# A change to a kernel

A Trainium2 kernel in Tile. Each change is traced through the code before it is run; then its result is given, and at the end why.

## The inputs

From the reference program:

~~~python
D_MODEL = 1024
BATCH = 1
SEQ = 512
DEPTH = 2
N_META = 16
D_MIX = D_MODEL
D_CONV = D_MIX // 2
CONV_WIDTH = 31
N_HEADS = 8
HEAD_DIM = 64
D_ATTN = N_HEADS * HEAD_DIM
N_IDX_HEADS = 8
IDX_DIM = 64
TOPK_MAX = 256
ROPE_THETA = 10000.0
Q_BLOCK = 64
POS_BLOCK = 128
LN_EPS = 1e-5
IDX_SCALE = IDX_DIM ** -0.5
IDX_W_SCALE = N_IDX_HEADS ** -0.5
DEEPNORM_ALPHA = (2.0 * DEPTH) ** 0.25
DEEPNORM_BETA = (8.0 * DEPTH) ** -0.25
IN_SIZES = [D_CONV, D_CONV, D_CONV, D_ATTN, D_ATTN, D_ATTN, D_ATTN,
            N_IDX_HEADS * IDX_DIM, IDX_DIM, N_IDX_HEADS]
D_IN = sum(IN_SIZES)
IN_SPLITS = [sum(IN_SIZES[:i + 1]) for i in range(len(IN_SIZES) - 1)]
DEPTH_2 = 1
ATT_HEADS = 8
ATT_KV_HEADS = 2
ATT_HEAD_DIM = 64
ATT_GROUP = ATT_HEADS // ATT_KV_HEADS
ATT_Q_DIM = ATT_HEADS * ATT_HEAD_DIM
ATT_KV_DIM = ATT_KV_HEADS * ATT_HEAD_DIM
WINDOW = 128
ATT_BLOCK = 128
ROPE_DIM = ATT_HEAD_DIM // 4
ROPE_THETA_2 = 500000.0
GLA_HEADS = 4
GLA_KEY_DIM = D_MODEL // 2
EPS = 1e-6
def setup_inputs(seed=0):
    out = dict(first_inputs(seed))
    for name, value in second_inputs(seed + 1).items():
        if name != "x":
            out[name + "_2"] = value
    return out
def setup_inputs(seed=0):
    import zlib
    import numpy as np
    out = dict(_drawn_inputs(seed))
    spreads = {}
    factors = {'conv_b': 8.0,
     'conv_ln_g': 8.0,
     'conv_ln_b': 8.0,
     'post_ln_g': 2.948,
     'post_ln_b': 2.848,
     'attn_sink_2': 64.0,
     'norm_ple_2': 10.952,
     'gla_gate_up_fwd_2': 4.27,
     'gla_gate_bias_fwd_2': 2.753,
     'gla_gate_up_bwd_2': 5.565,
     'gla_gate_bias_bwd_2': 2.76,
     'gla_norm_2': 4.999,
     'norm_ffn_2': 3.688}
    for name, (base, spread) in spreads.items():
        noise = np.random.default_rng([zlib.crc32(name.encode()), seed]).standard_normal(out[name].shape)
        drawn = base * np.exp(spread * noise) if base else spread * noise
        out[name] = __import__('jax').numpy.asarray(drawn.astype(out[name].dtype))
    for name, factor in factors.items():
        out[name] = (out[name] * factor).astype(out[name].dtype)
    return out
~~~

## The kernel

This version passes the check below. Parts that the changes do not touch are left out, as marked.

~~~python
import contextlib
import itertools
import math
import numpy as np
import concourse.bass as bass
import concourse.tile as tile
from concourse import mybir
F32 = mybir.dt.float32
F32R = mybir.dt.float32r
I32 = mybir.dt.int32
U32 = mybir.dt.uint32
BF16 = mybir.dt.bfloat16
AF = mybir.ActivationFunctionType
ALU = mybir.AluOpType
AX = mybir.AxisListType
PSUM = bass.MemoryType.PSUM
DRAM = bass.MemoryType.DRAM
D = 1024
S = 512
NM = 16
L = S + NM
KT = D // 128
W31 = 31
PAD = W31
CQ = 4
ALPHA = 4.0 ** 0.25
TOPK = min(256, L // 4)
BIG = 1e30
NEG_MARK = -3e38
WCOL = dict(a=0, g=512, zc=1024, q=1536, k=2048, v=2560, za=3072, qi=3584, kiwi=4096)
def constants():
# ... lines 32 to 35 left out
    cosT = np.cos(ang).astype(f).T[r % 32]
    sinT = np.sin(ang).astype(f).T[r % 32] * np.where((r % 64) < 32, -1, 1).astype(f)[:, None]
    p = np.arange(128)[:, None]
    c = np.arange(128)[None, :]
    fill = np.zeros((128, L), f)
    fill[:, L - 128:] = np.where(c <= p, 0.0, -BIG)
    base = np.eye(128, dtype=f)
    c1 = np.concatenate([cosT, sinT, fill, fill - f(BIG)], 1)
    rr = r % 64
    inv2 = (f(500000.0) ** (-np.arange(0, 16, 2, dtype=f) / f(16))).astype(f)
    invc = np.where(rr < 16, inv2[rr % 8], 0).astype(f)
    sgn = np.where(rr < 8, -1, 1).astype(f)
    perm = np.zeros((128, 128), f)
    for m in range(128):
        if m % 64 < 8:
            perm[m + 8, m] = 1
        elif m % 64 < 16:
            perm[m - 8, m] = 1
    same = (p // 64) == (c // 64)
    tri_f = np.where(same & (p <= c), 1.0 / 16, 0).astype(f)
    tri_b = np.where(same & (p >= c), 1.0 / 16, 0).astype(f)
    after = np.where(p > c, 1, 0).astype(f)
    wm = np.concatenate([np.where(c >= p, 0, -BIG), np.zeros((128, 128)), np.where(c <= p, 0, -BIG)], 1)
    c2 = np.concatenate([perm, tri_f, tri_b, after, wm, invc[:, None], sgn[:, None]], 1)
    c3 = np.concatenate([np.tile(np.arange(512), (128, 1)), 128 * np.arange(4)[None, :] + p], 1)
    return dict(c_base=base.astype(f), c_1=np.ascontiguousarray(c1, dtype=f), c_2=np.ascontiguousarray(c2, dtype=f),
                c_3=np.ascontiguousarray(c3, dtype=f))
class Net:
    def __init__(self, tc, I, out, dbg=None, upto=99):
        self.tc, self.nc, self.I, self.out, self.dbg = tc, tc.nc, I, out, dbg
        self.upto = upto
        self.bgq = []
        self.plan = [
            (('w', 'topk', 'tail', 'idx', 'proj', 'conv', 'att', 'ag', 'rest', 'fill'),
             ('ag0', 'idx', 'q', 'k', 'sc', 'ag3', 'v', 'cp3', 'ag1', 'ag2', 'cp2', 'topk', 'zc', 'att', 'za'),
             (2, 0, 1, 3),
             (2, 3, 1, 0),
             (0, 1,)),
            (('w', 'tail', 'idx', 'conv', 'proj', 'att', 'ag', 'topk', 'rest', 'fill'),
             ('idx', 'q', 'k', 'sc', 'ag2', 'v', 'cp2', 'ag3', 'ag0', 'cp3', 'ag1', 'cp1', 'topk', 'att', 'za', 'zc'),
             (2, 0, 1, 3),
             (2, 3, 1, 0),
             (0,)),
        ]
        self.order2 = ('w', 'crit', 'att', 'gla', 'main', 'late', 'fill')
        self.gn0, self.apull, self.gpull, self.ng = 2, 3, (1, 0, 2, 1), 0
        self.early = ("qk", "qk", "u", "szc", "cv", "qi", "xl", "xl", "parts", "v", "c1", "sm", "sm", "one", "raw", "raw", "raw", "hw", "hl")
        self.last = ("raw", "u", "szc", "qi")
        self.cycle = ("qk", "qk", "u", "szc", "cv", "qi", "xl", "xl", "v", "sm", "sm", "one", "raw", "raw", "raw", "hw", "hl")
        self.piece = 264
        self.swap = True
        self.stack = True
        self.sqsum, self.sqe, self.xlp = 'v', 'AAAAAAAA', ()
        self.pairs2 = False
        self.pairs, self.spare = False, None
        self.cur = None
        self.pos = 0
    def levels(self, *names):
        base = max([self.tc.cur_priority] + list(getattr(self, "prio", {}).values()))
        self.prio = {n: base + 20000 * k for k, n in enumerate(names)}
        self.cur = None
    @contextlib.contextmanager
    def lvl(self, name):
        old = self.cur
        self.go(name)
        yield
        self.go(old)
    def go(self, name):
        if self.cur is not None:
            self.prio[self.cur] = self.tc.cur_priority
        self.tc.cur_priority = self.prio[name]
        self.cur = name
    def sb(self, shape, name, tag=None, bufs=None, dt=F32):
        kw = {}
        if bufs is not None:
            kw["bufs"] = bufs
        return self.pool.tile(shape, dt, name=name, tag=tag or name, **kw)
    def ps(self, shape, name="s", tag="s", bufs=4):
        return self.psum.tile(shape, F32, name=name, tag=tag, bufs=bufs)
    def dump(self, name, ap):
        if self.dbg is not None and name in self.dbg:
            self.nc.sync.dma_start(self.dbg[name], ap)
    def bg(self, n):
        for _ in range(min(n, len(self.bgq) - self.pos)):
            f = self.bgq[self.pos]
            self.pos += 1
            f()
    def load_w(self, w2d, c0, n, kt=KT, half=False):
        with self.lvl("w"):
            raw = self.sb([128, kt, n], "raw", bufs=3)
            if half == "heads":
                for p in range(2):
                    self.nc.sync.dma_start(raw[64 * p:64 * p + 64], w2d[64 * kt * p:64 * kt * (p + 1), c0:c0 + n].rearrange("(x d) c -> d x c", x=kt))
                return raw
            wv = w2d.rearrange("(t p) c -> p t c", p=128)[:, :, c0:c0 + n]
            if half:
                self.nc.sync.dma_start(raw[:, 0:kt // 2], wv[:, kt // 2:])
                self.nc.sync.dma_start(raw[:, kt // 2:], wv[:, 0:kt // 2])
# ... lines 134 to 136 left out
    def split_w(self, raw_view, kt=KT, m=128):
        nc = self.nc
        with self.lvl("w"):
            wh = self.sb([128, kt, m], "wh", bufs=3, dt=F32R)
            wl = self.sb([128, kt, m], "wl", bufs=3, dt=F32R)
            nc.scalar.copy(wh, raw_view)
            nc.vector.tensor_sub(wl, raw_view, wh.bitcast(F32))
        return wh, wl
    def proj(self, w, m, x, kt, segs):
        nc = self.nc
        wh, wl = w
        xh, xl = x
        n = segs[0][1] - segs[0][0]
        if len(segs) > 1 or not self.pairs:
            ps = self.ps([128, len(segs), 512], "pp", "pp", 2)
        elif self.spare is not None:
            ps, self.spare = self.spare, None
        else:
            two = self.ps([128, 2, 512], "pp", "pp", 2)
            ps, self.spare = two[:, 0:1], two[:, 1:2]
        for t in range(kt):
# ... lines 158 to 165 left out
        return ps[:, :, :n]
    def proj_tiles(self, w2d, c0, ncol, x, kt, segs, half=False):
        for cc in range(0, ncol, 256):
            n = min(256, ncol - cc)
            raw = self.load_w(w2d, c0 + cc, n, kt, half)
            for k in range(0, n, 128):
                w = self.split_w(raw[:, :, k:k + 128], kt)
                yield (cc + k) // 128, self.proj(w, 128, x, kt, segs)
    def hilo(self, hi, lo, src):
        self.nc.scalar.copy(hi, src)
        self.nc.vector.tensor_sub(lo, src, hi.bitcast(F32))
    def transposes_to(self, xh, xl, col, src, rows=128):
        nc = self.nc
        for g in range(2):
            ps = self.ps([128, 4, 128], "tp")
            for k in range(4):
                e = 4 * g + k
                nc.tensor.transpose(ps[:, k, :rows], src[:rows, e * 128:(e + 1) * 128], self.ident[:rows, :rows])
            sl = (slice(None), slice(4 * g, 4 * g + 4), slice(col, col + rows))
            self.hilo(xh[sl], xl[sl], ps[:, :, :rows])
    def rope(self, ps, out, cos, sin, rows=128):
        nc = self.nc
        ns, n = ps.shape[1], ps.shape[2]
        v = lambda t: t.rearrange("p (s n) -> p s n", s=ns)
        sw = self.sb([128, ns * n], "sw", "pT", 4)
        for a, b in ((0, 32), (32, 0), (64, 96), (96, 64)):
            if a < rows:
                nc.scalar.copy(v(sw)[a:a + 32], ps[b:b + 32])
        nc.vector.tensor_mul(v(out)[:rows], ps[:rows], v(cos)[:rows])
        nc.vector.tensor_mul(sw[:rows], sw[:rows], sin[:rows])
        nc.vector.tensor_add(out[:rows], out[:rows], sw[:rows])
    def pair(self, out, k):
        nc = self.nc
        nc.vector.memset(out, 0.0)
        for p in range(2):
            a = slice(64 * p, 64 * p + 64)
            nc.scalar.copy(out[a, p], k[a])
    def halves(self, name, q):
        nc = self.nc
        t = self.sb([128, 2, 4, 128], name, "ya", 2, dt=F32R)
        for p in range(2):
            a, b = slice(64 * p, 64 * p + 64), slice(64 - 64 * p, 128 - 64 * p)
            nc.scalar.copy(t[a, p], q[a])
            nc.vector.tensor_sub(t[b, p], q[a], t[a, p].bitcast(F32))
        return t
    def dots(self, out, qs, p, x, kh, kl):
        nc = self.nc
        nc.tensor.matmul(out, qs[:, p, x, :], kh, start=True, stop=False)
        nc.tensor.matmul(out, qs[:, p, x, :], kl, start=False, stop=True)
    def meta_scores(self, name, tag, keys, q, func):
        pm = self.ps([128, S], "psm")
        self.burst([((pm[32 * x:32 * x + 32, :], keys[x].rearrange("p a m -> p (a m)"), q(x)), dict(start=True, stop=True)) for x in range(4)])
        t = self.sb([128, S], name, tag)
        self.nc.scalar.activation(t, pm, func)
        return t
    def burst(self, products, claim=None):
# ... lines 222 to 224 left out
        for args, kw in products:
            if first is None:
                first = self.nc.tensor.matmul(*args, **kw)
                if claim is not None:
                    self.tc.add_manual_dep(first.ins, claim.ins.name, mybir.DependencyInfo(mybir.DependencyClass.NoSync, mybir.DependencyReason.DATA),
# ... lines 230 to 233 left out
    def silu2(self, out, x, tmp):
        nc = self.nc
        nc.scalar.activation(tmp, x, AF.Tanh, scale=0.5)
        nc.vector.scalar_tensor_tensor(out, tmp, 1.0, x, op0=ALU.add, op1=ALU.mult)
    def rstd(self, out, var, eps):
        nc = self.nc
        nc.vector.tensor_scalar(out, var, eps, None, op0=ALU.add)
        nc.scalar.activation(out, out, AF.Sqrt)
        nc.vector.reciprocal(out, out)
    def layer(self, l):
        nc, I = self.nc, self.I
        w_in, w_out = I["w_in"][l], I["w_out"][l]
        hT = self.hT
        q0 = 0 if l == 0 else NM
        T = L - q0
        fsegs = ((0, 264), (264, 528))
        qsegs = fsegs if q0 == 0 else ((NM, L),)
        ns = len(qsegs)
        C, SN = self.c1[:, 0, :], self.c1[:, 1, :]
        seg = lambda t: t.rearrange("p (s n) -> p s n", s=ns)
        fseg = lambda t: t.rearrange("p (s n) -> p s n", s=2)
        order, seq, tseq, sseq, pconv = self.plan[l]
# ... lines 256 to 265 left out
        cvec = self.sb([128, 4, 34], "cvec")
# ... lines 267 to 278 left out
        cv = self.sb([128, 4, T], "cv")
        nc.vector.memset(u[:, :, :PAD], 0.0)
        prod = []
        def conv_tap(c, j):
            src = u[:, c, j + 1 + q0:j + 1 + q0 + T]
            if not prod:
                prod.append(self.sb([128, 2, L], "prod", "zM"))
            pr = prod[0][:, j % 2, :T] if j else cv[:, c, :]
            nc.scalar.activation(pr, src, AF.Identity, scale=taps[:, c, j + 1:j + 2], bias=0.0 if j else cvec[:, c, 31:32])
            if j:
                nc.gpsimd.tensor_tensor(cv[:, c, :], cv[:, c, :], pr, op=ALU.add)
        ready = {}
        def conv_operands(c):
# ... lines 292 to 301 left out
            ud = self.dram.tile([128, PAD + L], F32, name=f"ud{l}{c}")
# ... lines 303 to 309 left out
            ready[c] = w, us
        def conv_products(c):
            self.go("proj")
            n = T // 2
            w, us = ready.pop(c)
            ps = self.ps([128, 2, 512], "pp", "pp", 2)
            for k in range(2):
                products = []
                for e in range(8):
                    for g in (3, 2, 1, 0):
                        x0 = CQ * e + n * k
                        products.append(((ps[32 * g:32 * g + 32, k, :n], w[:, g, e, :], us[g][:, x0:x0 + n]),
                                         dict(start=e == 0, stop=e == 7, skip_group_check=True)))
                self.burst(products)
            nc.scalar.activation(cv[:, c, :].rearrange("p (k n) -> p k n", k=2), ps[:, :, :n], AF.Identity, scale=1.0, bias=cvec[:, c, 31:32])
        def p_ag(c):
            self.go("ag" if c in pconv else "proj")
            ps = []
            for n in ("a", "g"):
                raw = self.load_w(w_in, WCOL[n] + 128 * c, 128)
                ps.append(self.proj(self.split_w(raw), 128, hT, KT, fsegs))
            th = self.sb([128, L], "th", "rl", 3)
            nc.scalar.activation(fseg(th), ps[1], AF.Tanh, scale=0.5)
            nc.vector.scalar_tensor_tensor(fseg(u[:, c, PAD:]), fseg(th), 1.0, ps[0], op0=ALU.add, op1=ALU.mult)
            if c not in pconv:
                conv_operands(c)
                return
            self.go("conv")
            for j in range(W31):
                conv_tap(c, j)
# ... lines 340 to 342 left out
        ws = self.sb([128, 4, 8], "ws")
        qiT = self.sb([128, 4, S], "qiT", "qi")
        def p_idx():
            self.go("idx")
            raw = self.load_w(w_in, WCOL["kiwi"], 72)
# ... lines 348 to 364 left out
        def scores(i):
# ... lines 366 to 383 left out
                    rl = self.sb([128, hb, mw], "rl", bufs=3)
# ... lines 385 to 391 left out
            if i == 3:
                self.dump(f"sc{l}", acc)
        def topk(i):
            acc = accs[i]
            w = NM + 128 * (i + 1)
            m8 = self.sb([128, 8], "m8", bufs=4)
            for r in range((TOPK + 4) // 8):
                nc.vector.max(m8, acc)
                nc.vector.match_replace(acc, m8, acc, NEG_MARK)
            nc.vector.tensor_scalar(acc[:, :w], acc[:, :w], NEG_MARK / 2, BIG, op0=ALU.is_le, op1=ALU.mult)
            nc.vector.tensor_add(acc[:, :w], acc[:, :w], self.c1[:, 3, L - w:])
# ... lines 403 to 408 left out
            m8 = self.sb([128, 8], "m8", bufs=4)
# ... lines 410 to 426 left out
        turned = {}
        def p_scores():
            self.go("idx")
            turned["index"] = self.meta_scores("mTi", "up", [kib] * 4, lambda x: qiT[:, x, :], AF.Relu)
            self.pull(self.steps(*[scores(i) for i in sseq]), 100)
        def p_topk():
            self.go("topk")
            for i in tseq:
                (topk_short if i == 0 else topk)(i)
# ... lines 436 to 439 left out
        kmb = self.sb([128, 4, 2, NM], "kmb")
        def p_k():
            self.go("proj")
            for e, ps in self.proj_tiles(w_in, WCOL["k"], 512, hT, KT, fsegs):
                self.rope(ps, kT[:, e, :], C, SN)
                self.pair(kmb[:, e], kT[:, e, 0:NM])
        def p_q():
            self.go("proj")
            for e, ps in self.proj_tiles(w_in, WCOL["q"], 512, hT, KT, qsegs):
                self.rope(ps, qT[:, e, :T], C[:, q0:], SN[:, q0:])
        def p_v():
            self.go("proj")
            nc.vector.memset(vM, 0.0)
# ... lines 453 to 461 left out
                pt = self.ps([128, 4, 128], "tp")
# ... lines 463 to 468 left out
        def gated(col, r, src):
            if not gate_ready:
                rows_out.append((col, r, src))
                return
            sza = gate_ready[0]
            if r is None:
                dst = sza[:, :, col:col + 128]
                nc.vector.tensor_mul(dst, src.rearrange("p (x q) -> p x q", x=4), dst)
                return
            pt = self.ps([128, 4, 128], "tp")
            for k in range(4):
                nc.tensor.transpose(pt[:, k, :r], src[:r, k * 128:(k + 1) * 128], self.ident[:r, :r])
            nc.vector.tensor_mul(sza[:, :, col:col + r], pt[:, :, :r], sza[:, :, col:col + r])
        def normalise(po, ssum, rows, dst):
            rs = self.sb([128, 8], "rs", bufs=2)
            nc.vector.reciprocal(rs[:rows], ssum[:rows])
            nc.vector.tensor_scalar(rs[:rows], rs[:rows], 0.5, None, op0=ALU.mult)
            nc.vector.tensor_tensor(dst.rearrange("p (h d) -> p h d", h=8), po[:rows], rs[:rows, :, None].to_broadcast([rows, 8, 64]),
                                    op=ALU.mult)
# ... lines 488 to 510 left out
        def attn(i):
# ... lines 512 to 514 left out
            acc = accs[i]
            col = NM + 128 * i - q0
            qc = slice(col, col + 128)
            pm = self.ps([128, 8, NM], "psm")
            nc.tensor.transpose(pm.rearrange("p h k -> p (h k)"), turned["att"][:, 128 * i:128 * i + 128], self.ident)
            mx = self.sb([128, 8], "mx", bufs=2)
            mi = self.sb([128, 8], "mi", bufs=2)
# ... lines 522 to 528 left out
            def pv(x0, sms):
                n = hb * (i + 1)
                pTs = []
                for p in range(2):
                    pt = self.ps([128, 4, 128], "tp")
                    for x in range(hb):
                        for j in range(i + 1):
                            nc.tensor.transpose(pt[:, x * (i + 1) + j, :], sms[p][:, x, 128 * j:128 * (j + 1)], self.ident)
                    pTs.append(self.sb([128, 4, 128], "pT", bufs=4))
                    nc.scalar.copy(pTs[p][:, :n], pt[:, :n])
                products = []
                for x in range(hb):
                    for j in range(i + 1):
                        for p in (1, 0):
                            h = 2 * (x0 + x) + p
                            products.append(((po[64 * p:64 * p + 64, x0 + x, :], v[:, j, h * 64:(h + 1) * 64], pTs[p][:, x * (i + 1) + j, :]),
                                             dict(start=first[p], stop=False, skip_group_check=True)))
                            first[p] = False
                self.burst(products)
            pend = []
            for x0 in range(0, 4, hb):
# ... lines 550 to 553 left out
                for x in range(hb):
                    for p in (1, 0):
                        b = slice(64 * p, 64 * p + 64)
                        pairs.append(((pss[p][:, x, :], qT[b, x0 + x, qc], kT[b, x0 + x, NM:w]), dict(start=True, stop=True)))
                self.burst(pairs, pss[0][0:1, 0, 0:1])
                sms = []
                for p in range(2):
# ... lines 561 to 567 left out
                    for x in range(hb):
                        h = 2 * (x0 + x) + p
                        nc.scalar.activation(sm[:, x, :], sm[:, x, :], AF.Exp, bias=mx[:, h:h + 1], scale=0.125,
                                             accum_out=ssum[:, h:h + 1])
                    sms.append(sm)
                pend.append((x0, sms))
                yield
                while len(pend) > 1:
# ... lines 576 to 583 left out
            yield
            pt = self.ps([128, 128], "tp")
            nc.tensor.transpose(pt, smm.rearrange("p h k -> p (h k)"), self.ident)
            pT = self.sb([128, 128], "pT", bufs=4)
            nc.scalar.copy(pT, pt)
            for x in range(4):
                nc.tensor.matmul(po[:, x, :], vM[:, 128 * x:128 * x + 128], pT, start=False, stop=True, skip_group_check=True)
            rs = self.sb([128, 8], "rs", bufs=2)
            nc.vector.reciprocal(rs, ssum)
            nc.vector.tensor_scalar(rs, rs, 0.5, None, op0=ALU.mult)
            pr = self.ps([128, 4, 128], "tp")
            self.burst([((pr[64 * (h % 2):64 * (h % 2) + 64, h // 2, :], rs[:, h:h + 1].to_broadcast([128, 64]), self.ident),
                         dict(start=h < 2, stop=True, skip_group_check=True)) for h in range(8)])
            dst = yas[i // 2][:, i % 2, :]
            nc.scalar.copy(dst, pr.rearrange("p x q -> p (x q)"))
            nc.vector.tensor_mul(dst, dst, po.rearrange("p x q -> p (x q)"))
            gated(col, None, dst)
            yield
        szc = []
        def p_att():
            self.go("att")
            yas.extend(self.sb([128, 2, 512], "yas", "ya", 2) for _ in range(2))
            turned["att"] = self.meta_scores("mTa", "kiT", [kmb[:, x] for x in range(4)], lambda x: qT[:, x, NM - q0:L - q0], AF.Copy)
            gens = ([attn_meta()] if l == 0 else []) + [attn(i) for i in tseq]
            self.pull(self.steps(*gens), 1000)
        def p_za():
            self.go("rest")
            sza = self.sb([128, 4, T], "sza", "qi")
            gate_ready.append(sza)
            for e, ps in self.proj_tiles(w_in, WCOL["za"], 512, hT, KT, qsegs):
                tmp = self.sb([128, T], "th", "rl", 3)
                self.silu2(seg(sza[:, e, :]), ps, seg(tmp))
        def p_zc():
            self.go("rest")
            szc.append(self.sb([128, 4, T], "szc"))
            for e, ps in self.proj_tiles(w_in, WCOL["zc"], 512, hT, KT, qsegs):
                tmp = self.sb([128, T], "th", "rl", 3)
                self.silu2(seg(szc[0][:, e, :]), ps, seg(tmp))
        phases = dict(cp0=lambda: conv_products(0), cp1=lambda: conv_products(1), cp2=lambda: conv_products(2), cp3=lambda: conv_products(3), ag0=lambda: p_ag(0), ag1=lambda: p_ag(1), ag2=lambda: p_ag(2), ag3=lambda: p_ag(3), idx=p_idx, sc=p_scores, topk=p_topk, k=p_k, q=p_q, v=p_v, att=p_att, za=p_za, zc=p_zc)
        for n in seq:
            phases[n]()
        self.go("tail")
        clast = int([n for n in seq if n.startswith("ag")][-1][2])
        tw = 88 if T == L else 128
        nt = T // tw
        cst = self.sb([128, nt, 6], "cst", "ws")
        cmv = self.sb([128, nt, 2], "cmv")
        csc = self.sb([128, nt, 2], "csc")
        xt = []
        warm = self.sb([128, 1], "warm")
        nc.scalar.activation(warm, cv[:, clast, 0:1], AF.Abs)
        nc.scalar.activation(warm, warm, AF.Sqrt)
        for t in range(nt):
            ps = self.ps([128, 512], "tp")
            for c in range(4):
                nc.tensor.transpose(ps[:tw, c * 128:(c + 1) * 128], cv[:, c, t * tw:(t + 1) * tw], self.ident)
            x = self.sb([128, 512], "xct", "pT" if t < 4 else "rl", 4 if t < 4 else 3)
            nc.scalar.copy(x[:tw], ps[:tw])
            nc.vector.bn_stats(cst[:tw, t, :], ps[:tw])
            nc.vector.bn_aggr(cmv[:tw, t, :], cst[:tw, t, :])
            xt.append(x)
        self.rstd(csc[:tw, :, 0], cmv[:tw, :, 1], 1e-5)
        nc.scalar.activation(warm[:tw], csc[:tw, 0, 0:1], AF.Silu)
        nc.vector.scalar_tensor_tensor(csc[:tw, :, 1], cmv[:tw, :, 0], -1.0, csc[:tw, :, 0], op0=ALU.mult, op1=ALU.mult)
        for t in range(nt):
            if t % 2 == 0:
                nc.vector.tensor_scalar(xt[t][:tw], xt[t][:tw], csc[:tw, t, 0:1], csc[:tw, t, 1:2], op0=ALU.mult, op1=ALU.add)
            else:
                nc.scalar.activation(xt[t][:tw], xt[t][:tw], AF.Identity, scale=csc[:tw, t, 0:1], bias=csc[:tw, t, 1:2])
        for r in rows_out:
            gated(*r)
        sza = gate_ready[0]
        ya = [self.sb([128, 4, T], n, "sm", 2, dt=F32R) for n in ("yah", "yal")]
        for k in range(4):
            self.hilo(ya[0][:, k, :], ya[1][:, k, :], sza[:, k, :])
        yc = [self.sb([128, 4, T], n, t, dt=F32R) for n, t in (("ych", "u"), ("ycl", "szc"))]
        per = nt // ns
        for c in range(4):
            th = self.sb([128, T], "th", "rl", 3)
            for s in range(ns):
                pr = self.ps([128, per * tw], "tp")
                for t in range(per):
                    nc.tensor.transpose(pr[:, t * tw:(t + 1) * tw], xt[s * per + t][:tw, c * 128:(c + 1) * 128], self.ident[:tw, :tw])
                nc.scalar.activation(seg(th)[:, s, :], pr, AF.Silu, scale=cvec[:, c, 32:33], bias=cvec[:, c, 33:34])
            nc.vector.scalar_tensor_tensor(cv[:, c, :], th, 0.5, szc[0][:, c, :], op0=ALU.mult, op1=ALU.mult)
            self.hilo(yc[0][:, c, :], yc[1][:, c, :], cv[:, c, :])
        y = tuple((lambda t, k=k: ya[k][:, t, :] if t < 4 else yc[k][:, t - 4, :]) for k in range(2))
        z = self.sb([128, 4, D], "z", "qk")
        st = self.sb([128, 4, 8, 6], "st")
        if l == 0:
            zM = self.sb([NM, D], "zM")
            stM = self.sb([NM, 8, 6], "stM", "up")
        for e, ps in self.proj_tiles(w_out, 0, D, y, KT, fsegs if q0 == 0 else ((0, S),), half=True):
            ot = self.sb([128, T], "ot", "rl", 3)
            for k in range(2):
                nc.vector.scalar_tensor_tensor(seg(ot), seg(hT[k][:, e, q0:].bitcast(F32)), ALPHA, ps if k == 0 else seg(ot),
                                               op0=ALU.mult, op1=ALU.add)
            ec = slice(e * 128, (e + 1) * 128)
            pt = self.ps([128, 4, 128], "tp")
            for i in range(4):
                c0 = NM - q0 + 128 * i
                nc.tensor.transpose(pt[:, i, :], ot[:, c0:c0 + 128], self.ident)
            nc.scalar.copy(z[:, :, ec], pt)
            for i in range(4):
                nc.vector.bn_stats(st[:, i, e, :], z[:, i, ec])
            if l == 0:
                pm = self.ps([NM, 128], "pm")
                nc.tensor.transpose(pm, ot[:, 0:NM], self.ident)
                nc.scalar.copy(zM[:, ec], pm)
                nc.vector.bn_stats(stM[:, e, :], zM[:, ec])
        hot = self.ps([128, 128], "hot")
        for k in range(12 if l == 0 else 8):
            nc.tensor.matmul(hot, ot[:, 0:128], ot[:, T - 128:T], start=True, stop=True)
        mv = self.sb([128, 5, 2], "mv")
        sc = self.sb([128, 5, 2], "sc")
        nc.vector.memset(mv, 1.0)
        for i in range(4):
            nc.vector.bn_aggr(mv[:, i, :], st[:, i])
        if l == 0:
            nc.vector.bn_aggr(mv[:NM, 4, :], stM)
        self.rstd(sc[:, :, 0], mv[:, :, 1], 1e-5)
        nc.vector.scalar_tensor_tensor(sc[:, :, 1], mv[:, :, 0], -1.0, sc[:, :, 0], op0=ALU.mult, op1=ALU.mult)
        if l == 0:
            nc.vector.tensor_scalar(zM, zM, sc[:NM, 4, 0:1], sc[:NM, 4, 1:2], op0=ALU.mult, op1=ALU.add)
        for k in range(2):
            kc = slice(512 * k, 512 * k + 512)
            for i in range(4):
                if i % 2 == 0:
                    nc.vector.tensor_scalar(z[:, i, kc], z[:, i, kc], sc[:, i, 0:1], sc[:, i, 1:2], op0=ALU.mult, op1=ALU.add)
                else:
                    nc.scalar.activation(z[:, i, kc], z[:, i, kc], AF.Identity, scale=sc[:, i, 0:1], bias=sc[:, i, 1:2])
        if l == 0:
            self.new_hT()
# ... lines 717 to 725 left out
            nc.vector.tensor_tensor(tm, tm, bv[:, :, None].to_broadcast([128, KT, NM]), op=ALU.add)
            self.hilo(nh[:, :, 0:NM], nl[:, :, 0:NM], tm)
            for e in range(KT):
                pt = self.ps([128, 4, 128], "tp")
                for i in range(4):
                    nc.tensor.transpose(pt[:, i, :], z[:, i, e * 128:(e + 1) * 128], self.ident)
                ptf = pt.rearrange("p a b -> p (a b)")
                nc.scalar.activation(nh[:, e, NM:], ptf, AF.Identity, scale=gv[:, e:e + 1], bias=bv[:, e:e + 1])
                tt = self.sb([128, S], "tt", "rl", 3)
                if e % 2 == 0:
                    nc.vector.tensor_scalar(tt, ptf, gv[:, e:e + 1], bv[:, e:e + 1], op0=ALU.mult, op1=ALU.add)
                    nc.vector.tensor_sub(nl[:, e, NM:], tt, nh[:, e, NM:].bitcast(F32))
                else:
                    nc.scalar.activation(tt, nh[:, e, NM:].bitcast(F32), AF.Identity, bias=nb[:, e:e + 1])
                    nc.vector.scalar_tensor_tensor(nl[:, e, NM:], ptf, gv[:, e:e + 1], tt, op0=ALU.mult, op1=ALU.subtract)
        self.z, self.lnv = z, lnv
    def embedding_product(self):
        nc, I = self.nc, self.I
        old = self.cur
        self.go("fill")
        self.pled = self.dram.tile([S, D], F32, name="pled")
        pt_ = self.sb([128, 4, 256], "ptok", "wl", 3)
        nc.scalar.dma_start(pt_, I["p_2"][0, 0].rearrange("(i p) d -> p i d", p=128))
        w = []
        for t in range(2):
            w.append(self.sb([128, D], "wple", "wh", 3))
            nc.sync.dma_start(w[t], I["w_ple_2"][0, 128 * t:128 * t + 128])
        pT = self.sb([128, 2, S], "pTT", "wl", 3)
        for t in range(2):
            ps = self.ps([128, 4, 128], "tp")
            for i in range(4):
                nc.tensor.transpose(ps[:, i, :], pt_[:, i, t * 128:(t + 1) * 128], self.ident)
            nc.scalar.copy(pT[:, t, :], ps.rearrange("p a b -> p (a b)"))
        def part(i, ps=None):
            tk = slice(128 * i, 128 * (i + 1))
            with self.lvl("fill"):
                if ps is None:
                    ps = self.ps([128, 2, 512], "pp", "pp", 2)
                for s in range(2):
                    for q in range(0, 512, 128):
                        for t in range(2):
                            nc.tensor.matmul(ps[:, s, q:q + 128], pT[:, t, tk], w[t][:, s * 512 + q:s * 512 + q + 128], start=(t == 0), stop=(t == 1))
                pe = self.sb([128, D], "pe", "ya", 2)
                nc.scalar.copy(pe.rearrange("p (a b) -> p a b", a=2), ps)
                nc.scalar.dma_start(self.pled[tk, :], pe)
        self.go(old)
        return part
    def rms(self, dst, src, gain):
        nc = self.nc
        ss = self.sb([128, 1], "ss", bufs=2)
        nc.scalar.activation(dst, src, AF.Square, accum_out=ss)
        nc.vector.tensor_scalar(ss, ss, 1.0 / D, 1e-6, op0=ALU.mult, op1=ALU.add)
        nc.scalar.activation(ss, ss, AF.Sqrt)
        nc.vector.reciprocal(ss, ss)
        nc.vector.scalar_tensor_tensor(dst, src, ss, gain, op0=ALU.mult, op1=ALU.mult)
    def scaled(self, t, ps, raw):
        if raw:
            self.nc.scalar.copy(t, ps[:, 0, :])
        self.nc.vector.tensor_mul(t, t if raw else ps[:, 0, :], self.rs)
    def to_tokens(self, ps, evac, raw=False):
        nc = self.nc
        t = self.sb([128, S], "tt", "rl", 3)
        self.scaled(t, ps, raw)
        pt = self.ps([128, 4, 128], "tp")
        for i in range(4):
            nc.tensor.transpose(pt[:, i, :], t[:, 128 * i:128 * (i + 1)], self.ident)
        evac(pt)
    def rope2_tables(self):
# ... lines 794 to 797 left out
        nc.sync.dma_start(pi, self.bcast(self.I["positions_2"], 128))
        ang = self.sb([128, S], "ang", "pT", 4)
        nc.vector.tensor_copy(ang, pi)
        nc.vector.tensor_scalar(ang, ang, inv, None, op0=ALU.mult)
# ... lines 802 to 808 left out
        for cst in (c_1, c_2, c_3):
# ... lines 810 to 820 left out
    def rope2(self, ps, out, raw=False):
        nc = self.nc
        t = self.sb([128, S], "tt", "rl", 3)
        self.scaled(t, ps, raw)
        pr = self.ps([128, S], "prot")
        nc.tensor.matmul(pr, self.c2[:, 0:128], t, start=True, stop=True)
        t1 = self.sb([128, S], "t1", "rl", 3)
        nc.vector.tensor_mul(t1, t, self.cs2[:, 0, :])
        nc.vector.tensor_mul(t, pr, self.cs2[:, 1, :])
        nc.vector.tensor_add(out, t1, t)
# ... lines 831 to 872 left out
                pt = self.ps([128, 4, 128], "tp")
                for x in range(4):
                    nc.tensor.transpose(pt[:, x, :], sms[p][:, x, 128 * (j - b0):128 * (j - b0 + 1)], self.ident)
                pT = self.sb([128, 4, 128], "pT", bufs=4)
# ... lines 877 to 884 left out
    def steps(self, *gens):
        for g in gens:
            for _ in g:
                yield
    def pull(self, g, n=1, level=None):
        old = self.cur
        if level:
            self.go(level)
        for _ in range(n):
            next(g, None)
        if level:
            self.go(old)
    def gla_fwd(self, i):
        nc = self.nc
        tri = (self.c2[:, 128:256], self.c2[:, 256:384])
        after = self.c2[:, 384:512]
# ... lines 901 to 912 left out
        for d in range(2):
# ... lines 914 to 953 left out
            if d == 0:
                A = self.sb([128, 4, 128], "A", "ya", 2)
# ... lines 956 to 960 left out
        po = self.ps([128, 2, 512], "pp", "pp", 2)
# ... lines 962 to 976 left out
        pst = self.ps([128, 2, 512], "pp", "pp", 2)
# ... lines 978 to 987 left out
    def gla_norm(self, i, o):
        nc = self.nc
        ss = self.sb([128, 4], "gss", bufs=2)
        jk = self.sb([128, 256], "jk", "acc1")
        for h in range(4):
            nc.scalar.activation(jk, o[:, h * 256:(h + 1) * 256], AF.Square, accum_out=ss[:, h:h + 1])
        nc.vector.tensor_scalar(ss, ss, 1.0 / 256, 1e-6, op0=ALU.mult, op1=ALU.add)
        nc.scalar.activation(ss, ss, AF.Sqrt)
        nc.vector.reciprocal(ss, ss)
        ov = o.rearrange("p (h e) -> p h e", h=4)
        nc.vector.tensor_tensor(ov, ov, ss[:, :, None].to_broadcast([128, 4, 256]), op=ALU.mult)
        nc.sync.dma_start(self.onorm[128 * i:128 * (i + 1)], o)
# ... lines 1000 to 1007 left out
            po = self.ps([128, 2, 512], "pp", "pp", 2)
# ... lines 1009 to 1015 left out
    def second_block(self):
        nc, I = self.nc, self.I
# ... lines 1018 to 1021 left out
        seg = ((0, S),)
        self.h1d = self.dram.tile([KT, 128, S], F32, name="h1d")
        self.m1d = self.dram.tile([8, 128, S], F32, name="m1d")
        self.opart = [self.dram.tile([128, D], F32, name=f"opart{i}") for i in range(3)]
        self.onorm = self.dram.tile([S, D], F32, name="onorm")
# ... lines 1027 to 1047 left out
            pt = self.ps([128, 4, 128], "tp")
# ... lines 1049 to 1085 left out
        pr = self.ps([128, 4, 128], "pss")
# ... lines 1087 to 1091 left out
        raw = self.load_w(w_in, 512, 256)
# ... lines 1093 to 1107 left out
            raw = self.sb([128, KT, 2, 128], "raw", bufs=3)
# ... lines 1109 to 1111 left out
                wh = self.sb([128, KT, 2, 64], "wh", bufs=3, dt=F32R)
# ... lines 1113 to 1117 left out
        self.at = self.sb([128, 2, 4, S], "at", "qk", dt=F32R)
        self.dump("q2", self.q2)
        att = self.steps(*[self.window_attn(n) for n in range(4)])
        raw = self.sb([128, KT, 48], "raw", bufs=3)
# ... lines 1122 to 1125 left out
        ps = self.proj(self.split_w(raw, m=48), 48, xT, KT, seg)
# ... lines 1127 to 1135 left out
        for e, ps in self.proj_tiles(w_in, 1280, 512, xT, KT, seg):
# ... lines 1137 to 1139 left out
        for e, ps in self.proj_tiles(w_in, 768, 512, xT, KT, seg):
# ... lines 1141 to 1143 left out
        for e, ps in self.proj_tiles(w_in, 1792, 1024, xT, KT, seg):
            def ev(pt, e=e):
                for k in range(2):
                    nc.scalar.copy(self.gv[k][:, :, e * 128:(e + 1) * 128], pt[:, 2 * k:2 * k + 2, :])
# ... lines 1148 to 1166 left out
        at = (lambda t: self.at[:, 0, t, :], lambda t: self.at[:, 1, t, :])
        ga = self.proj_tiles(w_in, 3872, 1024, xT, KT, seg)
        ya = self.proj_tiles(I["w_branch_attn_2"][0], 0, 1024, at, 4, seg, half="heads")
        gr = self.proj_tiles(w_in, 2816, 1024, xT, KT, seg)
        self.sgd = self.dram.tile([8, 128, S], F32, name="sgd")
# ... lines 1172 to 1174 left out
            th = self.sb([128, S], "th", "rl", 3)
# ... lines 1176 to 1192 left out
        def gate():
            _, pg = next(ga)
            th = self.sb([128, S], "th", "rl", 3)
            nc.vector.tensor_mul(th, pg[:, 0, :], rs)
            nc.scalar.activation(th, th, AF.Tanh, scale=0.5)
            return th
# ... lines 1199 to 1205 left out
            pt = self.ps([128, 4, 128], "tp")
# ... lines 1207 to 1215 left out
        ya = self.proj_tiles(I["w_branch_gla_2"][0], 0, 1024, ygx, KT, seg)
# ... lines 1217 to 1228 left out
    def experts(self, mx):
        nc, I = self.nc, self.I
        NE, CAP = 16, 2 * S // 16
# ... lines 1232 to 1244 left out
        rows = self.dram.tile([S, D], F32, name="xrows")
# ... lines 1246 to 1249 left out
        for e, ps in self.proj_tiles(I["w_out_2"][0], 0, D, mx, KT, ((0, S),)):
# ... lines 1251 to 1263 left out
            pt = self.ps([128, 4, 128], "tp")
# ... lines 1265 to 1271 left out
                warm = self.sb([128, 1], "warm")
# ... lines 1273 to 1281 left out
        mv = self.sb([128, 4, 2], "mv2")
# ... lines 1283 to 1288 left out
        warm = self.sb([128, 1], "warm")
# ... lines 1290 to 1311 left out
        idx = self.sb([NE, CAP], "idx", "cvec", dt=U32)
# ... lines 1313 to 1320 left out
                pe = self.ps([128, 2, 512], "pp", "pp", 2)
# ... lines 1322 to 1331 left out
        per = self.sb([128, 2, NE // 2], "per")
# ... lines 1333 to 1335 left out
        slots = self.sb([128, NE // 2], "slots", dt=U32)
# ... lines 1337 to 1342 left out
        def at_step(k, f, *args):
            tasks.append((k, next(order), f, args))
        def gained(xf, pt, g, gain):
            gs = slice(4 * g, 4 * g + 4)
            nc.vector.tensor_tensor(xf[:, gs], pt, gain[:, gs, None].to_broadcast([128, 4, 128]), op=ALU.mult)
# ... lines 1348 to 1356 left out
            pt = self.ps([128, 4, 128], "tp")
# ... lines 1358 to 1361 left out
        def gather_rows(j, st):
            st["xr"] = self.sb([128, D], "xr")
            nc.gpsimd.indirect_dma_start(st["xr"], None, rows, bass.IndirectOffsetOnAxis(ap=slots[:, j:j + 1], axis=0))
        def gather_cols(j, st):
            xf = self.sb([128, KT, 128], "xf", "ya", 2)
            for g in range(2):
                pt = self.ps([128, 4, 128], "tp")
                for k in range(4):
                    with self.tc.issue_after(self.latest.ins):
                        nc.tensor.transpose(pt[:, k, :], st["xr"][:, g * 512 + k * 128:g * 512 + (k + 1) * 128], self.ident)
                gained(xf, pt, g, gf)
            xfs[j] = xf
        def post_gate(j, ps):
            gates[j] = self.sb([128, D], "glo", "zM")
            nc.scalar.activation(v2(gates[j]), ps, AF.Silu)
        def post_up(j, ps):
            ul = self.sb([128, D], "ulo", "c1")
            nc.vector.tensor_mul(ul.rearrange("p (t a q) -> p a q t", t=KT, a=2), gates.pop(j).rearrange("p (a q t) -> p a q t", t=KT, a=2),
                                 ps.rearrange("p a (q t) -> p a q t", t=KT))
            hids[j] = []
            for g in range(2):
                pt = self.ps([128, 4, 128], "tp")
                for k in range(4):
                    nc.tensor.transpose(pt[:, k, :], ul[:, g * 512 + k * 128:g * 512 + (k + 1) * 128], self.ident)
                hids[j].append(self.sb([128, 4, 128], "hid", "pT", 4))
                nc.scalar.copy(hids[j][g], pt)
        def post_down(j, ps):
            Ys[j] = self.sb([128, 2, D], "Y", "c1", dt=F32R)
            for s in range(2):
                sl, w = slice(512 * s, 512 * s + 512), per[:, 1, j:j + 1]
                nc.scalar.activation(Ys[j][:, 0, sl], ps[:, s, :], AF.Copy, scale=w)
                nc.vector.scalar_tensor_tensor(Ys[j][:, 1, sl], ps[:, s, :], w, Ys[j][:, 0, sl].bitcast(F32), op0=ALU.mult, op1=ALU.subtract)
        def scat_init(j):
            ohts[j] = self.sb([128, S], "oht", "rl", 3, dt=F32R)
            nc.vector.tensor_scalar(ohts[j], iota, per[:, 0, j:j + 1], None, op0=ALU.is_equal)
        def scat(j, i, s):
            ps = self.ps([128, 512], "psc")
            for k in range(2):
                nc.tensor.matmul(ps, ohts[j][:, 128 * i:128 * (i + 1)], Ys[j][:, k, s * 512:(s + 1) * 512], start=(k == 0), stop=(k == 1))
            zs = z[:, i, s * 512:(s + 1) * 512]
            nc.vector.tensor_add(zs, zs, ps)
        NP = NE // 2
# ... lines 1404 to 1418 left out
        def run_tasks(k):
            while True:
                due = sorted(t for t in tasks if t[0] <= k)
                if not due:
                    return
                tasks.remove(due[0])
                due[0][2](*due[0][3])
# ... lines 1426 to 1484 left out
                    ps = self.ps([128, 2, 512], "pp", "pp", 2)
# ... lines 1486 to 1515 left out
        warm = self.sb([128, 1], "warm")
        def rms4():
            for i in range(4):
                jk = self.sb([128, D], "jk", "zM" if i % 2 else "c1")
                nc.scalar.activation(jk, z[:, i, :], AF.Square, accum_out=ss[:, i:i + 1])
            nc.vector.tensor_scalar(ss, ss, 4.0 / D, 4e-6, op0=ALU.mult, op1=ALU.add)
            nc.scalar.activation(ss, ss, AF.Sqrt)
            nc.vector.reciprocal(ss, ss)
        def gate_in(i):
            xh = self.sb([128, KT, 128], "xh", "wh", 3, dt=F32R)
            xl = self.sb([128, KT, 128], "xl", "wl", 3, dt=F32R)
            for g in range(2):
                pt = self.ps([128, 4, 128], "tp")
                for k in range(4):
                    nc.tensor.transpose(pt[:, k, :], z[:, i, 512 * g + 128 * k:512 * g + 128 * k + 128], self.ident)
                self.hilo(xh[:, 4 * g:4 * g + 4], xl[:, 4 * g:4 * g + 4], pt)
            xs.append((xh, xl))
# ... lines 1533 to 1535 left out
            ps = [self.ps([128, 2, 512], "pp", "pp", 2)] * 2
            if i == 3:
                ps[1] = self.ps([128, 2, 512], "pp", "pp", 2)
            th = self.sb([128, D], "th", "zM" if i % 2 else "c1")
# ... lines 1540 to 1582 left out
    def bcast(self, ap, n):
        return bass.AP(tensor=ap.tensor, offset=ap.offset, ap=[[0, n]] + [list(x) for x in ap.ap[1:]])
    def new_hT(self):
        self.hT = (self.sb([128, KT, L], "hTh", "xh", dt=F32R), self.sb([128, KT, L], "hTl", "xl", dt=F32R))
    def first_block(self):
        nc, I = self.nc, self.I
        self.ident = self.sb([128, 128], "base")
# ... lines 1590 to 1595 left out
        self.c1 = self.sb([128, 4, L], "c1")
# ... lines 1597 to 1607 left out
    def build(self):
        tc = self.tc
        with tc.tile_pool(name="sb", bufs=1) as self.pool, tc.tile_pool(name="ps", bufs=1, space=PSUM) as self.psum, \
                tc.tile_pool(name="dr", bufs=1, space=DRAM) as self.dram:
            self.first_block()
            if self.upto > 1:
                self.second_block()
def kernel(**inputs):
# ... lines 1616 to 1619 left out
    arrays, I = {}, {}
    for name, a in list(inputs.items()) + list(constants().items()):
        a = np.ascontiguousarray(a)
        arrays[f"in_{name}"] = a
        I[name] = nc.dram_tensor(f"in_{name}", a.shape, mybir.dt.from_np(a.dtype), kind="ExternalInput").ap()
    out = nc.dram_tensor("out_0", (1, S, D), F32, kind="ExternalOutput").ap()
# ... lines 1626 to 1630 left out
~~~

## The check

Each version is built for the chip and then run in the instruction-level simulator with its race detector on. The run must end, and the outputs must be finite and agree with the reference within bounds. A version can fail by a data race, a semaphore race, a deadlock, NaN or inf, wrong values, a read of memory that it has not written, or a refusal by the build. The simulator fills memory that was never written with NaN and refuses most reads of bytes that still belong to an earlier tile. Tile gives a tile its slot at its first write; tiles of one tag take their slots in the order in which the code first writes them, while other ready work may be reordered; a deadlock over slots is found when the kernel is built. The race detector takes semaphore waits and drains, with what follows from them, as order. Queue order serves between TensorE's matmuls and transposes, except in the row-tile case below; on another engine it does not order a compute instruction's write after an earlier compute instruction's read, whatever the distance. It also counts as data races, when nothing orders them, two engines on one PSUM bank and 32-partition quadrant, reads included; two matmuls from different row tiles of one tiling mode into one bank and quadrant; and two Pool instructions in which different Q7 cores both read or both write the same 16 partitions, the cores being counted from each operand's start partition. A wait on an engine's compute instruction covers its earlier compute instructions. Most reads of SBUF or PSUM bytes last written under another tensor's name are refused, padding included.

## Change 1, to the kernel above

~~~diff
--- before.py
+++ after.py
@@ -66,16 +66,16 @@
         self.upto = upto
         self.bgq = []
         self.plan = [
-            (('w', 'topk', 'tail', 'idx', 'proj', 'conv', 'att', 'ag', 'rest', 'fill'),
-             ('ag0', 'idx', 'q', 'k', 'sc', 'ag3', 'v', 'cp3', 'ag1', 'ag2', 'cp2', 'topk', 'zc', 'att', 'za'),
+            (('w', 'topk', 'tail', 'idx', 'proj', 'conv', 'att', 'ag', 'ln', 'rest', 'fill'),
+             ('ag0', 'idx', 'q', 'k', 'sc', 'ag3', 'v', 'cp3', 'ag2', 'ag1', 'topk', 'zc', 'att', 'ln', 'za'),
+             (2, 0, 1, 3),
+             (2, 3, 1, 0),
+             (0, 1, 2,)),
+            (('w', 'tail', 'idx', 'conv', 'proj', 'att', 'ag', 'topk', 'ln', 'rest', 'fill'),
+             ('idx', 'q', 'k', 'sc', 'ag2', 'v', 'cp2', 'ag3', 'ag1', 'cp3', 'ag0', 'topk', 'zc', 'att', 'ln', 'za'),
              (2, 0, 1, 3),
              (2, 3, 1, 0),
              (0, 1,)),
-            (('w', 'tail', 'idx', 'conv', 'proj', 'att', 'ag', 'topk', 'rest', 'fill'),
-             ('idx', 'q', 'k', 'sc', 'ag2', 'v', 'cp2', 'ag3', 'ag0', 'cp3', 'ag1', 'cp1', 'topk', 'att', 'za', 'zc'),
-             (2, 0, 1, 3),
-             (2, 3, 1, 0),
-             (0,)),
         ]
         self.order2 = ('w', 'crit', 'att', 'gla', 'main', 'late', 'fill')
         self.gn0, self.apull, self.gpull, self.ng = 2, 3, (1, 0, 2, 1), 0
@@ -619,61 +619,63 @@
             for e, ps in self.proj_tiles(w_in, WCOL["zc"], 512, hT, KT, qsegs):
                 tmp = self.sb([128, T], "th", "rl", 3)
                 self.silu2(seg(szc[0][:, e, :]), ps, seg(tmp))
-        phases = dict(cp0=lambda: conv_products(0), cp1=lambda: conv_products(1), cp2=lambda: conv_products(2), cp3=lambda: conv_products(3), ag0=lambda: p_ag(0), ag1=lambda: p_ag(1), ag2=lambda: p_ag(2), ag3=lambda: p_ag(3), idx=p_idx, sc=p_scores, topk=p_topk, k=p_k, q=p_q, v=p_v, att=p_att, za=p_za, zc=p_zc)
+        yc = []
+        def p_ln():
+            self.go("ln")
+            tw = 88 if T == L else 128
+            nt = T // tw
+            per = nt // ns
+            cst = self.sb([128, nt, 6], "cst", "ws")
+            cmv = self.sb([128, nt, 2], "cmv")
+            csc = self.sb([128, nt, 2], "csc")
+            half = self.sb([128, 4, 2], "lnh", "m8", 4)
+            nc.vector.tensor_scalar(half, cvec[:, :, 32:34], 0.5, None, op0=ALU.mult)
+            xa = self.sb([128, 4, 512], "xca", "u")
+            xb = self.sb([128, 2, 512], "xcb", "k2l") if nt > 4 else None
+            xt = [xa[:, t, :] if t < 4 else xb[:, t - 4, :] for t in range(nt)]
+            for t0 in range(0, nt, 2):
+                ps = self.ps([128, 2, 512], "pp", "pp", 2)
+                for t in (t0, t0 + 1):
+                    for c in range(4):
+                        nc.tensor.transpose(ps[:tw, t - t0, c * 128:(c + 1) * 128], cv[:, c, t * tw:(t + 1) * tw], self.ident)
+                    nc.scalar.copy(xt[t][:tw], ps[:tw, t - t0])
+                    nc.vector.bn_stats(cst[:tw, t, :], ps[:tw, t - t0])
+                    nc.vector.bn_aggr(cmv[:tw, t, :], cst[:tw, t, :])
+            self.rstd(csc[:tw, :, 0], cmv[:tw, :, 1], 1e-5)
+            nc.vector.scalar_tensor_tensor(csc[:tw, :, 1], cmv[:tw, :, 0], -1.0, csc[:tw, :, 0], op0=ALU.mult, op1=ALU.mult)
+            for t in range(nt):
+                nc.vector.tensor_scalar(xt[t][:tw], xt[t][:tw], csc[:tw, t, 0:1], csc[:tw, t, 1:2], op0=ALU.mult, op1=ALU.add)
+            yc.extend(self.sb([128, 4, T], n, t, dt=F32R) for n, t in (("ych", "cv"), ("ycl", "szc")))
+            for c in range(4):
+                ps = self.ps([128, 2, 512], "pp", "pp", 2)
+                for s in range(ns):
+                    for t in range(per):
+                        nc.tensor.transpose(ps[:, s, t * tw:(t + 1) * tw], xt[s * per + t][:tw, c * 128:(c + 1) * 128], self.ident[:tw, :tw])
+                pr = ps[:, 0:ns, 0:per * tw]
+                th = self.sb([128, T], "th", "rl", 3)
+                x = self.sb([128, T], "cx", "rl", 3)
+                nc.scalar.activation(seg(th), pr, AF.Tanh, scale=half[:, c, 0:1], bias=half[:, c, 1:2])
+                nc.vector.tensor_scalar(seg(x), pr, half[:, c, 0:1], half[:, c, 1:2], op0=ALU.mult, op1=ALU.add)
+                nc.vector.scalar_tensor_tensor(th, th, 1.0, x, op0=ALU.add, op1=ALU.mult)
+                nc.vector.scalar_tensor_tensor(x, th, 0.5, szc[0][:, c, :], op0=ALU.mult, op1=ALU.mult)
+                self.hilo(yc[0][:, c, :], yc[1][:, c, :], x)
+        phases = dict(cp0=lambda: conv_products(0), cp1=lambda: conv_products(1), cp2=lambda: conv_products(2), cp3=lambda: conv_products(3), ag0=lambda: p_ag(0), ag1=lambda: p_ag(1), ag2=lambda: p_ag(2), ag3=lambda: p_ag(3), idx=p_idx, sc=p_scores, topk=p_topk, k=p_k, q=p_q, v=p_v, att=p_att, za=p_za, zc=p_zc, ln=p_ln)
         for n in seq:
             phases[n]()
         self.go("tail")
-        clast = int([n for n in seq if n.startswith("ag")][-1][2])
-        tw = 88 if T == L else 128
-        nt = T // tw
-        cst = self.sb([128, nt, 6], "cst", "ws")
-        cmv = self.sb([128, nt, 2], "cmv")
-        csc = self.sb([128, nt, 2], "csc")
-        xt = []
-        warm = self.sb([128, 1], "warm")
-        nc.scalar.activation(warm, cv[:, clast, 0:1], AF.Abs)
-        nc.scalar.activation(warm, warm, AF.Sqrt)
-        for t in range(nt):
-            ps = self.ps([128, 512], "tp")
-            for c in range(4):
-                nc.tensor.transpose(ps[:tw, c * 128:(c + 1) * 128], cv[:, c, t * tw:(t + 1) * tw], self.ident)
-            x = self.sb([128, 512], "xct", "pT" if t < 4 else "rl", 4 if t < 4 else 3)
-            nc.scalar.copy(x[:tw], ps[:tw])
-            nc.vector.bn_stats(cst[:tw, t, :], ps[:tw])
-            nc.vector.bn_aggr(cmv[:tw, t, :], cst[:tw, t, :])
-            xt.append(x)
-        self.rstd(csc[:tw, :, 0], cmv[:tw, :, 1], 1e-5)
-        nc.scalar.activation(warm[:tw], csc[:tw, 0, 0:1], AF.Silu)
-        nc.vector.scalar_tensor_tensor(csc[:tw, :, 1], cmv[:tw, :, 0], -1.0, csc[:tw, :, 0], op0=ALU.mult, op1=ALU.mult)
-        for t in range(nt):
-            if t % 2 == 0:
-                nc.vector.tensor_scalar(xt[t][:tw], xt[t][:tw], csc[:tw, t, 0:1], csc[:tw, t, 1:2], op0=ALU.mult, op1=ALU.add)
-            else:
-                nc.scalar.activation(xt[t][:tw], xt[t][:tw], AF.Identity, scale=csc[:tw, t, 0:1], bias=csc[:tw, t, 1:2])
         for r in rows_out:
             gated(*r)
         sza = gate_ready[0]
         ya = [self.sb([128, 4, T], n, "sm", 2, dt=F32R) for n in ("yah", "yal")]
         for k in range(4):
             self.hilo(ya[0][:, k, :], ya[1][:, k, :], sza[:, k, :])
-        yc = [self.sb([128, 4, T], n, t, dt=F32R) for n, t in (("ych", "u"), ("ycl", "szc"))]
-        per = nt // ns
-        for c in range(4):
-            th = self.sb([128, T], "th", "rl", 3)
-            for s in range(ns):
-                pr = self.ps([128, per * tw], "tp")
-                for t in range(per):
-                    nc.tensor.transpose(pr[:, t * tw:(t + 1) * tw], xt[s * per + t][:tw, c * 128:(c + 1) * 128], self.ident[:tw, :tw])
-                nc.scalar.activation(seg(th)[:, s, :], pr, AF.Silu, scale=cvec[:, c, 32:33], bias=cvec[:, c, 33:34])
-            nc.vector.scalar_tensor_tensor(cv[:, c, :], th, 0.5, szc[0][:, c, :], op0=ALU.mult, op1=ALU.mult)
-            self.hilo(yc[0][:, c, :], yc[1][:, c, :], cv[:, c, :])
-        y = tuple((lambda t, k=k: ya[k][:, t, :] if t < 4 else yc[k][:, t - 4, :]) for k in range(2))
+        y = tuple((lambda t, k=k: yc[k][:, t, :] if t < 4 else ya[k][:, t - 4, :]) for k in range(2))
         z = self.sb([128, 4, D], "z", "qk")
         st = self.sb([128, 4, 8, 6], "st")
         if l == 0:
             zM = self.sb([NM, D], "zM")
             stM = self.sb([NM, 8, 6], "stM", "up")
-        for e, ps in self.proj_tiles(w_out, 0, D, y, KT, fsegs if q0 == 0 else ((0, S),), half=True):
+        for e, ps in self.proj_tiles(w_out, 0, D, y, KT, fsegs if q0 == 0 else ((0, S),)):
             ot = self.sb([128, T], "ot", "rl", 3)
             for k in range(2):
                 nc.vector.scalar_tensor_tensor(seg(ot), seg(hT[k][:, e, q0:].bitcast(F32)), ALPHA, ps if k == 0 else seg(ot),
~~~

### Trace

**Step 1. The hunks in order.**
- Plan: a level `'ln'` is added and both sequences gain phase `ln`. Layer 0 has pconv (0, 1, 2) and products only for c = 3. Layer 1 has pconv (0, 1) and products for 2 and 3. `zc` comes before `att`, and `za` comes last.
- New `p_ln`: small tiles `cst` (tag ws), `cmv`, `csc`, `half` (tag m8, 4); big tiles `xca` (tag u), `xcb` (tag k2l), `ych` (tag cv), `ycl` (tag szc); `th` and `cx` (tag rl, 3). PSUM tag pp replaces tp.
- `phases` gains `ln`.
- The tail loses the old layer norm, its two `warm` activations, `clast` and the `yc` loop.
- `y` puts `yc` first, and the output projection drops `half=True`.

**Step 2. Is every convolution channel made exactly once?** Layer 0: ag0, ag2 and ag1 have c in pconv, so each runs `conv_tap` for j = 0..30. ag3 goes through `conv_operands(3)`, and cp3 comes later in `seq`. Layer 1: ag1 and ag0 run taps; ag2 and ag3 store operands, with cp2 and cp3 after them. Every `ready.pop(c)` finds its key, and cv[:, 0..3] is written before `ln`. This closes. The body of `conv_operands` is partly left out, but its call is unchanged.

**Step 3. Weight row order.** With `half`, `load_w` put tiles 4..7 of w_out in raw[0:4], which matched `ya` at t < 4. Now `y` returns `yc` at t < 4 and `ya` after it, and the load is in natural order. Convolution channels still meet rows 0..511 and attention rows 512..1023. The pairing is the same.

**Step 4. Statistics and shapes in `p_ln`.** Layer 0: T = 528, tw = 88, nt = 6, ns = 2, per = 3. Trip t0 = 0 takes t = 0, 1; t0 = 2 takes 2, 3; t0 = 4 takes 4, 5, which land in `xb[:, 0]` and `xb[:, 1]`. Each `ps[:tw, k]` is 512 fp32, one 2 KiB bank. The second loop writes `ps[:, s, 0:264]`, again inside one bank, and `pr` is `ps[:, 0:2, 0:264]`, which matches `seg(th)`, [128, 2, 264]. Layer 1: tw = 128, nt = 4, ns = 1, per = 4, `pr` is [128, 1, 512]. Shapes agree. VectorE instructions with a PSUM operand have only that one tensor from PSUM, as the Trainium skill's PSUM page requires.

**Step 5. Arithmetic.** `half` is 0.5·(gain, bias), so `x` is v/2 and `th` is tanh(v/2). (th + 1)·x = v·sigmoid(v), which is silu(v). The next line multiplies it by 0.5 and by `szc`, like the old Silu line followed by 0.5. The values agree.

**Step 6. Tags u, cv and m8.** `xca` is 8192 bytes; `u` must cover indices up to PAD + L = 559 columns by 4, 8944 bytes. Its first write waits for the last reader of `u`, and none comes after the convolution phases. `ych` takes cv's slot at the first `hilo`, after the transposes, which are the last readers of `cv`; the new loop no longer writes `cv`. `half` is 8 floats, like `m8`. These close. The other users of k2l are not printed, so its size cannot be formed.

**Step 7. Tag szc with tag rl: can `ycl` get its slot?** `szc` is `self.sb([128, 4, T], "szc")` with no bufs, and the pool is opened with `bufs=1`. `ycl` is on the same tag, also without bufs, so there is one slot. The first write of `ycl` is the `tensor_sub(lo, ...)` in `hilo` at c = 0. It needs `szc` released, and a release depends on all accessors of the tile. The last accessors are the reads `szc[0][:, c, :]` at c = 1, 2, 3. So lo(0) must run after the multiply of c = 3.

In the earlier code that was met by reordering: the multiply wrote `cv[:, c, :]`, a persistent tile, and `th` was free right after it, so c = 1..3 could run ahead of lo(0). Here the product goes into `x`, which is itself an rl tile.

**Step 8. The loop by hand, rl having 3 slots.**
- c = 0: `th0` and `x0` take two slots. After the multiply `th0` is released. `x0` stays, because lo(0) reads it and lo(0) waits for the release of `szc`.
- c = 1: `th1` and `x1` take the other two; all three are in use. After the multiply `th1` is released. `x0` and `x1` stay.
- c = 2: `th2` takes the third slot at its Tanh. `x2` is first written by `tensor_scalar(seg(x), pr, ...)` and needs a slot. `x0` and `x1` wait for lo(0) and lo(1). `th2` is released only after the multiply of c = 2, which needs `x2`.
- c = 3 is never reached: `th3` comes after `x2` in the tag's write order.

The cycle: x2 needs a slot of x0, x1 or th2; x0 needs lo(0); lo(0) needs the release of `szc`; that needs the multiplies of c = 2 and c = 3; those need x2.

**Step 9. Can something else break the cycle?** Reordering does not help: tiles of one tag are first written in code order, and even if `x2` were written before `th2`, c = 2 would need `th2` as well, with x0 and x1 still holding two slots. All printed rl tiles ask for 3 buffers. hi(0) goes to `ych` in the cv slot and can run, but `x0` is still read by lo(0). Other phases' rl tiles can only take slots, not add them. Layer 1 has the same loop over c with the same three slots.

**Step 10. Remaining places.** Moving `zc` before `att` only makes `szc` live longer, and it is written before `ln` reads it. `za` last still sets `gate_ready` before the tail's `gated(*r)`; rows from `attn` go to `rows_out`, a path already there. The removed `warm` activations wrote a scratch tile that no printed line of this layer reads later.

**Step 11. Weighing.** The one finding, in steps 7 and 8, depends only on printed lines: one slot for szc, three for rl, four trips that each keep an `x` until a write that waits for all four. It holds on every schedule and is met while slots are assigned at build. A space refusal through k2l is possible but not shown. The forecast is a deadlock over slots, found by the build.

Verdict before the run: it deadlocks (chance of passing: 3 in 100).

### Result

The version deadlocked.

~~~text
DeadlockException: Deadlock detected!
Tile mv_8124 (needed by I-8126, InstMemset from kernel.py::701) is waiting for a slot of tag 'mv' (without tag= or offset=, a tile's tag is its name) of pool 'sb' (bufs=1); all of that tag's slots are held by mv_4110.
Tile c2_8149 (needed by I-8151, InstDMACopy from kernel.py::1031) is waiting for a slot of tag 'c1' of pool 'sb' (bufs=1); all of that tag's slots are held by c1_72.
Tile pick_12865 (needed by I-12866, InstMemset from kernel.py::1239) is waiting for a slot of tag 'kmb' of pool 'sb' (bufs=1); all of that tag's slots are held by kmb_4258.
Tile zT_8765 (needed by I-8766, InstMemset from kernel.py::1130) is waiting for a slot of tag 'acc2' of pool 'sb' (bufs=1); all of that tag's slots are held by acc_4253.
Tile raw_3813 (needed by I-3814, InstDMACopy from kernel.py::135) is waiting for a slot of tag 'raw' (without tag= or offset=, a tile's tag is its name) of pool 'sb' (bufs=3); all of that tag's slots are held by raw_3391, raw_3529, raw_3671.
Tile wh_3449 (needed by I-3451, InstTensorCopy from kernel.py::142) is waiting for a slot of tag 'wh' (without tag= or offset=, a tile's tag is its name) of pool 'sb' (bufs=3); all of that tag's slots are held by wh_3279, wh_3335, wh_3393.
Tile ycl_3215 (needed by I-3230, InstTensorTensor from kernel.py::176) is waiting for a slot of tag 'szc' of pool 'sb' (bufs=1); all of that tag's slots are held by szc_2363.
Tile pp_3283 (needed by I-3284, InstMatmult from kernel.py::163) is waiting for a slot of tag 'pp' (without tag= or offset=, a tile's tag is its name) of pool 'ps' (bufs=2); all of that tag's slots are held by pp_3246, pp_3261.
Tile cx_3254 (needed by I-3256, InstTensorScalarPtr from kernel.py::658) is waiting for a slot of tag 'rl' of pool 'sb' (bufs=3); all of that tag's slots are held by cx_3224, cx_3239, th_3253.
If the tiles on a line above must be live at the same time, raise bufs= for their tag or give some of them another tag.
[cut]
~~~

## Trying a fix

Steps 7 and 8 found it: `ycl_3215` waits for the one `szc` slot, held by `szc_2363`, while `cx_3254` waits behind `cx_3224`, `cx_3239` and `th_3253`. The product needs storage outside `rl`, and `ycl` a tag free of it: `szc` in place and `u` serve.

~~~diff
--- before.py
+++ after.py
@@ -646,5 +646,5 @@
             for t in range(nt):
                 nc.vector.tensor_scalar(xt[t][:tw], xt[t][:tw], csc[:tw, t, 0:1], csc[:tw, t, 1:2], op0=ALU.mult, op1=ALU.add)
-            yc.extend(self.sb([128, 4, T], n, t, dt=F32R) for n, t in (("ych", "cv"), ("ycl", "szc")))
+            yc.extend(self.sb([128, 4, T], n, t, dt=F32R) for n, t in (("ych", "cv"), ("ycl", "u")))
             for c in range(4):
                 ps = self.ps([128, 2, 512], "pp", "pp", 2)
@@ -658,6 +658,6 @@
                 nc.vector.tensor_scalar(seg(x), pr, half[:, c, 0:1], half[:, c, 1:2], op0=ALU.mult, op1=ALU.add)
                 nc.vector.scalar_tensor_tensor(th, th, 1.0, x, op0=ALU.add, op1=ALU.mult)
-                nc.vector.scalar_tensor_tensor(x, th, 0.5, szc[0][:, c, :], op0=ALU.mult, op1=ALU.mult)
-                self.hilo(yc[0][:, c, :], yc[1][:, c, :], x)
+                nc.vector.scalar_tensor_tensor(szc[0][:, c, :], th, 0.5, szc[0][:, c, :], op0=ALU.mult, op1=ALU.mult)
+                self.hilo(yc[0][:, c, :], yc[1][:, c, :], szc[0][:, c, :])
         phases = dict(cp0=lambda: conv_products(0), cp1=lambda: conv_products(1), cp2=lambda: conv_products(2), cp3=lambda: conv_products(3), ag0=lambda: p_ag(0), ag1=lambda: p_ag(1), ag2=lambda: p_ag(2), ag3=lambda: p_ag(3), idx=p_idx, sc=p_scores, topk=p_topk, k=p_k, q=p_q, v=p_v, att=p_att, za=p_za, zc=p_zc, ln=p_ln)
         for n in seq:
~~~

Each `th` and `x` now ends inside its own trip, so three `rl` slots suffice. `ycl` waits only for `xca`, whose last reads are the transposes of c = 3; these need no `ycl`. Its 8448 bytes fit in the 8944 of `u`, and products stay in `szc` until the subtractions. The space and left-out users of `k2l`, and slot orders in the second block that the deadlock hid, remain the risk. Chance of passing: 80 in 100.

The patched version passed the check.

The run confirms that both moves together remove the deadlock and that space and values hold; neither edit was tested alone, and the patched version was not run on a chip. The try's "The product needs storage outside `rl`" is too strong. By the printed lines the move of `ycl` to `u` would open the cycle alone: its first write would wait only for the transposes of c = 3, and these need the `pp` slot of c = 1 and no third pair of `rl` tiles. Keeping the product in `szc` would not be enough alone, because the subtraction of c = 0 would read `szc` while its output waited for the release of `szc`. The patch cures the fault and takes back no part of the change. The first low-half write now waits for the transposes of c = 3, where it had waited for that trip's multiply, which depends on them. No printed line shows another place to mend.

## Why change 1 failed

The deciding rules are that a tile gets its slot at its first write, as the check states, and that a slot is released only after all accessors of its tile, which the holders in the message bear out. Before the change the products went into `cv[:, c, :]`, a tile outside `rl`, so all four multiplies could run before the first write of `ycl`.

On a chip. The build stops while the instructions are being ordered, so no program exists and nothing reaches a chip.

The trace in hindsight. Steps 7 and 8 decided it. Too strong in step 8: "c = 3 is never reached". The message has `pp_3261`, the PSUM tile of c = 3, holding a slot, so a transpose of c = 3 had been placed; only its Tanh and what follows are never reached, and that `th3` comes after `x2` in the tag's write order is right. False in step 1: "its two `warm` activations"; the diff removes three, with `AF.Abs`, `AF.Sqrt` and `AF.Silu`, which changes nothing in the verdict. Step 6 left the k2l size open on left-out lines; the patched version keeps `xcb` on `k2l` and passes, so that doubt is settled.

To carry over. When a loop's result moves from a persistent tile into a rotating one, check whether its last reader writes a tile whose slot is freed only by later trips of the same loop, and count the rotating slots held until then.
